# A change to a kernel

A Trainium2 kernel in Tile. Each change is traced through the code before it is run; then its result is given, and at the end why.

## The inputs

From the reference program:

~~~python
D_MODEL = 1024
BATCH = 1
SEQ = 1024
DEPTH = 2
N_META = 16
D_RNN = D_MODEL
LRU_HEADS = 16
LRU_HEAD_DIM = D_RNN // LRU_HEADS
CONV_A = 4
LRU_C = 8.0
D_CONV = D_MODEL
CONV_B = 3
N_GROUPS = 4
EXPERTS_PER_GROUP = 8
N_EXPERTS = N_GROUPS * EXPERTS_PER_GROUP
TOP_K = 2
D_EXPERT = D_MODEL // 2
BLK = 128
N_MIXERS = 2
N_A_LAYERS = (DEPTH + 1) // 2
N_B_LAYERS = DEPTH // 2
ALPHA = (2.0 * DEPTH) ** 0.25
BETA = (8.0 * DEPTH) ** -0.25
LN_EPS = 1e-5
kernel_name = "hybrid_rglru_shortconv_hmoe_deepnorm"
_drawn_inputs = setup_inputs
def setup_inputs(seed: int = 0) -> dict:
    key = jax.random.key(seed)
    ks = jax.random.split(key, 24)
    def nrm(k, shape, scale):
        return jax.random.normal(k, shape, jnp.float32) * scale
    u = jax.random.uniform(ks[10], (N_A_LAYERS, D_RNN), jnp.float32, 0.9, 0.999)
    a0 = u ** (1.0 / LRU_C)
    lru_lambda = jnp.log(a0) - jnp.log1p(-a0)
    return {
        "x": nrm(ks[0], (BATCH, SEQ, D_MODEL), 1.0),
        "meta_tokens": nrm(ks[1], (N_META, D_MODEL), 1.0),
        "lru_w_in": nrm(ks[2], (N_A_LAYERS, D_MODEL, 2 * D_RNN), D_MODEL ** -0.5),
        "lru_conv_w": nrm(ks[3], (N_A_LAYERS, CONV_A, D_RNN), CONV_A ** -0.5),
        "lru_conv_b": nrm(ks[4], (N_A_LAYERS, D_RNN), 0.01),
        "lru_w_a": nrm(ks[5], (N_A_LAYERS, LRU_HEADS, LRU_HEAD_DIM, LRU_HEAD_DIM), LRU_HEAD_DIM ** -0.5),
        "lru_b_a": nrm(ks[6], (N_A_LAYERS, D_RNN), 0.01),
        "lru_w_i": nrm(ks[7], (N_A_LAYERS, LRU_HEADS, LRU_HEAD_DIM, LRU_HEAD_DIM), LRU_HEAD_DIM ** -0.5),
        "lru_b_i": nrm(ks[8], (N_A_LAYERS, D_RNN), 0.01),
        "lru_lambda": lru_lambda,
        "lru_w_out": nrm(ks[9], (N_A_LAYERS, D_RNN, D_MODEL), BETA * D_RNN ** -0.5),
        "sc_w_in": nrm(ks[11], (N_B_LAYERS, D_MODEL, 3 * D_CONV), D_MODEL ** -0.5),
        "sc_conv_w": nrm(ks[12], (N_B_LAYERS, CONV_B, D_CONV), CONV_B ** -0.5),
        "sc_w_out": nrm(ks[13], (N_B_LAYERS, D_CONV, D_MODEL), BETA * D_CONV ** -0.5),
        "moe_w_group": nrm(ks[14], (DEPTH, D_MODEL, N_GROUPS), D_MODEL ** -0.5),
        "moe_b_group": nrm(ks[15], (DEPTH, N_GROUPS), 0.01),
        "moe_w_expert": nrm(ks[16], (DEPTH, D_MODEL, N_EXPERTS), D_MODEL ** -0.5),
        "moe_b_expert": nrm(ks[17], (DEPTH, N_GROUPS, EXPERTS_PER_GROUP), 0.01),
        "moe_w_gate": nrm(ks[18], (DEPTH, N_EXPERTS, D_MODEL, D_EXPERT), D_MODEL ** -0.5),
        "moe_w_up": nrm(ks[19], (DEPTH, N_EXPERTS, D_MODEL, D_EXPERT), D_MODEL ** -0.5),
        "moe_w_down": nrm(ks[20], (DEPTH, N_EXPERTS, D_EXPERT, D_MODEL), BETA * D_EXPERT ** -0.5),
        "ln_g": 1.0 + nrm(ks[21], (DEPTH, 2, D_MODEL), 0.02),
        "ln_b": nrm(ks[22], (DEPTH, 2, D_MODEL), 0.02),
    }
def setup_inputs(seed=0):
    import zlib
    import numpy as np
    out = dict(_drawn_inputs(seed))
    spreads = {}
    factors = {'meta_tokens': 2.791,
     'lru_conv_b': 3.072,
     'lru_b_a': 49.766,
     'lru_b_i': 52.925,
     'moe_b_group': 29.095,
     'moe_b_expert': 8.0}
    for name, (base, spread) in spreads.items():
        noise = np.random.default_rng([zlib.crc32(name.encode()), seed]).standard_normal(out[name].shape)
        drawn = base * np.exp(spread * noise) if base else spread * noise
        out[name] = __import__('jax').numpy.asarray(drawn.astype(out[name].dtype))
    for name, factor in factors.items():
        out[name] = (out[name] * factor).astype(out[name].dtype)
    return out
~~~

## The kernel

This version passes the check below. Parts that the changes do not touch are left out, as marked.

~~~python
import math
from contextlib import ExitStack
import concourse.bass as bass
import concourse.tile as tile
from concourse import mybir
from concourse.bass import ds
from concourse.masks import make_identity
from concourse._compat import with_exitstack
F32 = mybir.dt.float32
F32R = mybir.dt.float32r
BF = mybir.dt.bfloat16
I32 = mybir.dt.int32
AF = mybir.ActivationFunctionType
OP = mybir.AluOpType
AX = mybir.AxisListType
D = 1024
S = 1024
NM = 16
T = S + NM
KD = D // 128
NG = 4
NE = 32
F = 512
KF = F // 128
SLOT = 128
ALPHA = math.sqrt(2.0)
# ... lines 27 to 45 stand in the diff
def hybrid(ctx, tc, x, meta_tokens, lru_w_in, lru_conv_w, lru_conv_b, lru_w_a, lru_b_a, lru_w_i, lru_b_i,
           lru_lambda, lru_w_out, sc_w_in, sc_conv_w, sc_w_out, moe_w_group, moe_b_group, moe_w_expert,
           moe_b_expert, moe_w_gate, moe_w_up, moe_w_down, ln_g, ln_b, out, dbg=None, cap=SLOT, stop=None):
    nc = tc.nc
    dbg = dbg or {}
    NLV = -(-(S + 2) // SLOT) if cap == SLOT else -(-(S + 2 - cap) // SLOT) + 1
    NCOL = NLV * NE
    NOV = (2 * (S + 2)) // SLOT if cap == SLOT else 64
    cst = ctx.enter_context(tc.tile_pool(name="cst", bufs=1))
    pgs = ctx.enter_context(tc.tile_pool(name="pgs", bufs=1))
    sml = ctx.enter_context(tc.tile_pool(name="sml", bufs=2))
    psp = ctx.enter_context(tc.tile_pool(name="psp", bufs=1, space=bass.MemoryType.PSUM))
    drm = ctx.enter_context(tc.tile_pool(name="drm", bufs=1, space=bass.MemoryType.DRAM))
    ctx.enter_context(tc.manual_schedule())
    V, A, P, PE, SP = nc.vector, nc.scalar, nc.gpsimd, nc.tensor, nc.sync
    A_LIVE, B_LIVE, OUT_LIVE = NPAGES - 15, NPAGES - 9, NPAGES - 10
    live = [0]
    spacer = cst.tile([1, 1], F32, name="spacer")
    def page(dt=F32, name="pg"):
        live[0] += 1
        assert live[0] <= NPAGES, f"{live[0]} pages at {name}"
        return pgs.tile([128, PAGE], dt, name=name, tag="pg", bufs=NPAGES)
    def free(*ts):
        live[0] -= len(ts)
    def bank(name="bk"):
        return psp.tile([128, 512], F32, name=name, tag="bk", bufs=8)
    def f(ap):
        return ap.bitcast(F32)
    def split(src, hi, lo, eng=V):
        A.activation(hi, src, AF.Copy)
        eng.tensor_tensor(lo, src, f(hi), op=OP.subtract)
# ... lines 77 to 81 left out
        items.append(dict(src=src, shape=shape))
# ... lines 83 to 87 left out
    u2_it, u1_it, sc_it = {}, {}, {}
# ... lines 89 to 103 left out
        sc_it[c] = [item(wcol(sc_w_in[0], q * D + 128 * c, 128), (KD, 128)) for q in (2, 1, 0)]
    so_it = [item(wrow(sc_w_out[0], 128 * c, 1), (1, D)) for c in range(KD)]
# ... lines 106 to 108 left out
    def load_next():
        it = items[n_loaded[0]]
        k, n = it["shape"]
        it["raw"] = page(name="wraw")
        it["v"] = lambda t: t[:, :k * n].rearrange("p (k n) -> p k n", k=k)
        SP.dma_start(it["v"](it["raw"]), it["src"])
        n_loaded[0] += 1
    def split_next(eng):
# ... lines 117 to 126 stand in the diff
    def pump(maxlive):
        while live[0] < maxlive and n_loaded[0] < limit[0]:
            load_next()
    def need(i, ahead=1, eng=V):
        while n_split[0] <= min(i + ahead, limit[0] - 1):
            split_next(eng)
        return items[i]
    def drop(i):
# ... lines 135 to 142 stand in the diff
        if j == 8:
            SP.dma_start(xt[j][:NM, :D], meta_tokens)
        else:
            SP.dma_start(xt[j][:, :D], x[0, 128 * j:128 * j + 128, :])
    for j in (8, 0, 1):
        load_x(j)
    load_next()
# ... lines 150 to 158 stand in the diff
                    (48, lru_b_i[0].rearrange("(c p) -> c p", p=128)),
                    (56, lru_lambda[0].rearrange("(c p) -> c p", p=128)),
                    (64, sc_conv_w[0].rearrange("t (c p) -> (t c) p", p=128)),
                    (88, ln_g[0, 1].rearrange("(c p) -> c p", p=128)),
                    (96, ln_b[0, 1].rearrange("(c p) -> c p", p=128))):
        P.dma_start(par_r[r0:r0 + src.shape[0]], src)
    for w, src in enumerate((ln_g, ln_b)):
        for l in range(2):
            r0 = 16 * w + 8 * l
            P.dma_start(par_r2[r0:r0 + 8], src[l, 0].rearrange("(c p) -> c p", p=128))
    par = cst.tile([128, 136], F32, name="par")
    hb2 = cst.tile([128, 2, KD], F32, name="hb2")
    ecst = cst.tile([128, KD], F32, name="ecst")
# ... lines 172 to 202 stand in the diff
            r = cst.tile([128, 9, 2, 4], F32, name=f"rec{l}")
            V.memset(r, 0.0)
            ri = r.bitcast(I32)
            for w, st in ((0, 0), (1, rows)):
                if l == 0:
                    P.iota(ri[:, 0:1, :, w], pattern=[[0, 1], [st, 2]], base=S, channel_multiplier=1)
# ... lines 209 to 218 stand in the diff
            P.dma_start(b[:, NG:], bass.AP(tensor=be.tensor, offset=be.offset, ap=[[0, 128], [1, NE]]))
            rbias.append(b)
            tabs.append(drm.tile([SLOT * NCOL, 4], F32, name=f"tab{l}"))
            hdr.append(drm.tile([rows, D], F32, name=f"hd{l}"))
            ysd.append(drm.tile([2 * rows, D], F32, name=f"ys{l}"))
        dumm = page(name="dumm")
        P.memset(dumm[:, :512].bitcast(I32), BIG)
        P.memset(dumm[:, :512].rearrange("p (a w) -> p a w", w=4)[:, :, 2:4], 0.0)
        for l in range(2):
            for c0 in range(0, 4 * NCOL, 512):
                n = min(512, 4 * NCOL - c0)
                P.dma_start(tabs[l].rearrange("(s c) w -> s (c w)", s=SLOT)[:, c0:c0 + n], dumm[:, :n])
        free(dumm)
# ... lines 232 to 251 stand in the diff
        for i in range(2):
            V.bn_stats(st[:n, i], s[i][:n] if isinstance(s, list) else s[:n, 512 * i:512 * i + 512])
        mv = sml.tile([128, 2], F32, name="bnmv", bufs=4)
        V.bn_aggr(mv[:n], st[:n])
        ve = sml.tile([128, 1], F32, name="ve", bufs=4)
        V.tensor_scalar(ve[:n], mv[:n, 1:2], EPS, None, op0=OP.add)
        rs = sml.tile([128, 1], F32, name="rs", bufs=6)
        P.tensor_tensor(rs[:n], ve[:n], mhalf[:n], op=OP.pow)
        dst["mv"], dst["rs"] = mv, rs
    def ln_shift(d, n=128):
        nb = sml.tile([128, 1], F32, name="nb", bufs=6)
# ... lines 263 to 267 left out
    def ln_affine(s, h, e0, e1):
        e0.tensor_tensor(s[:, :D], s[:, :D], lnp["g"][:, :D], op=OP.mult)
        e1.tensor_tensor(h[:, :D], s[:, :D], lnp["b"][:, :D], op=OP.add)
# ... lines 271 to 274 left out
    def transposes(src):
        bks = []
        for a in range(2):
# ... lines 278 to 281 left out
            bks.append(bk)
        return bks
    def sm(shape, name, dt=F32, bufs=1):
        return sml.tile([128] + shape, dt, name=name, bufs=bufs)
    def route_logits(l, m, i, hT, st):
        if i == 0:
            st["lg"] = bank("lg")
# ... lines 289 to 302 stand in the diff
            return ap[:, :, None].to_broadcast([128, m, w])
        def row(ap, w):
            return ap[:, None, :w].to_broadcast([128, m, w])
        gm, gi, sg = sm([m], "gm"), sm([m], "gi"), sm([m], "sg")
        tg, c4, rg = sm([m, NG], "tg"), sm([m, NG], "c4"), sm([m, NG], "rg")
        em, tmp = sm([m, NE], "em"), sm([m, NE], "tmp")
        e4 = [128, m, NG, NE // NG]
        vals, dv = sm([2, m], "vals"), sm([2, m], "dv")
        oh, ix = sm([2, m, NE], "oh", bufs=2), sm([2, m], "ix", bufs=2)
# ... lines 312 to 323 left out
        V.tensor_reduce(gm, g4, axis=AX.X, op=OP.max)
        V.tensor_tensor(tg, g4, bc(gm, NG), op=OP.subtract)
        A.activation(tg, tg, AF.Tanh, scale=0.5)
        V.tensor_tensor(c4, g4, bc(gm, NG), op=OP.is_equal)
        V.scalar_tensor_tensor(c4, c4, -64.0, row(iota32b, NG), op0=OP.mult, op1=OP.add)
        V.tensor_reduce(gi, c4, axis=AX.X, op=OP.min)
        V.tensor_tensor(c4, row(iota32, NG), bc(gi, NG), op=OP.not_equal)
        V.scalar_tensor_tensor(em.rearrange("p m (g e) -> p m g e", g=NG), c4[:, :, :, None].to_broadcast(e4), -1e30,
                               L[:, :, NG:].rearrange("p m (g e) -> p m g e", g=NG), op0=OP.mult, op1=OP.add)
        for i in range(2):
# ... lines 334 to 344 left out
            V.tensor_reduce(ix[:, i], tmp, axis=AX.X, op=OP.min)
            next(gates, None)
            V.tensor_tensor(oh[:, i], row(iota32, NE), bc(ix[:, i], NE), op=OP.is_equal)
            if i == 0:
                V.scalar_tensor_tensor(em, oh[:, 0], -3e30, em, op0=OP.mult, op1=OP.add)
        M = sm([m, NE], "M", BF, bufs=2)
        V.tensor_tensor(M, oh[:, 0], oh[:, 1], op=OP.add)
# ... lines 352 to 364 stand in the diff
        for i in range(m):
            o = rk[:, NE * i:NE * i + NE]
            PE.matmul(o, tri, M[:, i], start=True, stop=prev is None and i == 0)
            for q in range(i):
# ... lines 369 to 374 stand in the diff
        for p in parts[2:]:
            V.tensor_tensor(acc, acc, p, op=OP.add)
        macc[l] = acc
        V.tensor_tensor(oh, oh, rk[:, None, :m * NE].rearrange("p i (m e) -> p i m e", m=m)
# ... lines 379 to 385 stand in the diff
        V.tensor_reduce(lv, lq, axis=AX.X, op=OP.add)
        if cap != SLOT:
            ge = sm([2, m], "gec")
            V.tensor_scalar(ge, lv, 1.0, float(SLOT - cap), op0=OP.is_ge, op1=OP.mult)
            V.tensor_tensor(r2, r2, ge, op=OP.add)
        V.scalar_tensor_tensor(r2, r2, float(NCOL), ix, op0=OP.mult, op1=OP.add)
        di = sm([2, m], "di", I32, bufs=2)
        V.scalar_tensor_tensor(di, lv, float(NE - SLOT * NCOL), r2, op0=OP.mult, op1=OP.add)
        for t, j in enumerate(tiles):
            n = 2 if j == META else 128
            for i in range(2):
                P.memset(spacer, 0.0)
                dm = P.indirect_dma_start(out=tabs[l], out_offset=bass.IndirectOffsetOnAxis(ap=di[:n, i, t:t + 1], axis=0),
                                          in_=recs[l][:n, pos + t, i, :], in_offset=None)
# ... lines 400 to 405 stand in the diff
        PE.matmul(cnt, ones, macc[l], start=True, stop=True)
# ... lines 407 to 413 stand in the diff
        nn = cst.tile([1, 1], I32, name=f"nn{l}")
        V.tensor_copy(nn, cum[0:1, NE - 1:NE])
        V.tensor_tensor(jj, nb, cum, op=OP.subtract)
        V.tensor_scalar(jj, jj, pcol, None, op0=OP.add)
        V.tensor_tensor(m2, jj, nb, op=OP.is_lt)
        V.scalar_tensor_tensor(m1, jj, 0.0, m2, op0=OP.is_ge, op1=OP.mult)
        V.tensor_tensor(m2, m1, iota32, op=OP.mult)
        V.scalar_tensor_tensor(m1, jj, 1.0, m1, op0=OP.add, op1=OP.mult)
        V.tensor_reduce(el[:, 0:1], m2, axis=AX.X, op=OP.add)
        V.tensor_reduce(el[:, 1:2], m1, axis=AX.X, op=OP.add)
        V.scalar_tensor_tensor(el[:, 1:2], el[:, 1:2], float(NE), el[:, 0:1], op0=OP.mult, op1=OP.add)
        for q in range(2):
            PE.matmul(tp[:, q], el[:, q:q + 1], ident[:, :NOV], start=True, stop=True)
        li = cst.tile([1, 2, NOV], I32, name=f"li{l}")
# ... lines 428 to 433 stand in the diff
            e = SP.value_load(li[0:1, 0, ds(i, 1)], min_val=0, max_val=NE - 1)
            col = SP.value_load(li[0:1, 1, ds(i, 1)], min_val=0, max_val=NCOL - 1)
# ... lines 436 to 448 stand in the diff
                nw[0] += 1
                SP.dma_start(wp, src)
                return wp
            xv = xT[:, :D].rearrange("p (k n) -> p k n", k=KD)
            tb2 = transposes(og)
            for a, bk in enumerate(tb2):
# ... lines 455 to 463 left out
            hb, hT = hp[:, :F], hp[:, F:2 * F]
# ... lines 465 to 470 left out
            for q in range(KF):
                wv = wload(moe_w_down[l, ds(e, 1), 128 * q:128 * q + 128, :].rearrange("o p n -> p o n"), 1)
                for a in range(2):
                    PE.matmul(tb2[a], hT[:, 128 * q:128 * q + 128], wv[:, 0, 512 * a:512 * a + 512],
                              start=q == 0, stop=q == KF - 1)
            for a in range(2):
# ... lines 477 to 488 stand in the diff
                                 in_offset=bass.IndirectOffsetOnAxis(ap=tv[:, e, 0:1], axis=0),
                                 bounds_check=rows - 1, oob_is_err=False)
        def xpose(e):
            xh, xl = page(F32R, "xh"), page(F32R, "xl")
            for a, bk in enumerate(transposes(xg[e % 2])):
                split(bk, xh[:, 512 * a:512 * a + 512], xl[:, 512 * a:512 * a + 512])
            X[e] = (xh, xl)
        def proj(e, its, bk, part=range(4)):
            xh, xl = X[e]
            for j in part:
                it = need(its[j], LEAD)
                for k in range(2):
                    kk = 2 * j + k
                    sl = slice(128 * kk, 128 * kk + 128)
                    PE.matmul(bk, xh[:, sl], it["h"][:, k], start=kk == 0, stop=False)
# ... lines 504 to 511 stand in the diff
            A.activation(hb, gb, AF.Silu)
            V.tensor_tensor(hb, hb, ub, op=OP.mult)
            HB[e] = hb
        def hpose(e):
            bk = bank("htr")
            hb = HB.pop(e)
            for q in range(KF):
                PE.transpose(bk[:, 128 * q:128 * q + 128], hb[:, 128 * q:128 * q + 128], ident)
            hp = page(F32R, "hp")
# ... lines 521 to 523 left out
        def down(e):
            hp = HB.pop(e)
            hh, hl = hp[:, :F], hp[:, F:2 * F]
            yb = [bank("yb") for _ in range(2)]
            for q in range(KF):
                it = need(down_it[l, e][q], LEAD)
                sl = slice(128 * q, 128 * q + 128)
                for st, w in ((hh, "h"), (hl, "h"), (hh, "l")):
                    for a in range(2):
# ... lines 533 to 558 stand in the diff
            if e > 0:
                hpose(e - 1)
            if e < NE:
# ... lines 562 to 564 left out
            if e < NE:
                if e + 1 < NE:
                    xpose(e + 1)
                    if e + 3 < NE:
                        gather(e + 3)
                ub = bank("ub")
# ... lines 571 to 579 stand in the diff
        for i, c_ in enumerate(cols):
            t = page(name="gb")
            v = t[:, :D].rearrange("p (k n) -> p k n", k=KD)
            V.tensor_copy(v, c_[:, :, None].to_broadcast([128, KD, 128]))
# ... lines 584 to 597 stand in the diff
        UNIT = 0.22
        seq = sum(BLOCKS[l], [])
        todo, clk, cnt = [], [0.0], [0]
        gs, res, nrm, hts, st, ys = {}, {}, {}, {}, {}, {}
        group = {j: r for r in ROUTES[l] for j in r}
        def at(t, fn, *args):
            cnt[0] += 1
            todo.append((t, cnt[0], fn, args))
# ... lines 606 to 619 left out
        def s1(j, halves=range(2)):
            for a in halves:
                sl = slice(512 * a, 512 * a + 512)
                V.scalar_tensor_tensor(res[j][:, sl], res[j][:, sl], ALPHA, ys[j][a], op0=OP.mult, op1=OP.add)
        def s2(j):
            nrm[j] = {}
# ... lines 626 to 637 stand in the diff
                hts[j] = page(name="hTr")
            for a in halves:
                bk = bank("tr")
                for i in range(4):
                    k = 4 * a + i
                    PE.transpose(bk[:, 128 * i:128 * i + 128], res[j][:, 128 * k:128 * k + 128], ident)
                A.activation(hts[j][:, 512 * a:512 * a + 512], bk, AF.Copy)
        def lg(j):
            r = group[j]
            route_logits(l, len(r), r.index(j), hts[j], st.setdefault(r[0], {}))
# ... lines 648 to 655 stand in the diff
            gsplit(*gs[j], gp[j], 0, cuts[0])
        need(its[0], 2, P)
        late = last_chunk()
        have = [0]
        def finish():
            for _ in late[have[0]]:
# ... lines 662 to 668 left out
        for bi, tiles in enumerate(BLOCKS[l]):
            last = bi == nb_ - 1
            for j in tiles:
                ys[j] = [bank("wo") for _ in range(2)]
            for a, k in [(a, k) for a in (("l", 0, 1) if last else ("",)) for k in range(KD)]:
                it = need(its[k], 3, P) if bi == 0 else items[its[k]]
# ... lines 675 to 704 left out
                for _ in range(4):
                    if bi == 0 and have[0] < len(late) and next(late[have[0]], None) is None:
                        finish()
                        break
                if not last and k == (KD - 1 if bi == 0 else 3):
                    for j in BLOCKS[l][bi + 1]:
                        whole(j)
# ... lines 712 to 718 stand in the diff
            for i, j in enumerate(tiles):
                t1 = t0 + 3.0 * i
                half = ([1],) if last else ()
                at(t1, s1, j, *half)
                at(t1 + 0.1, s2, j)
                at(t1 + 2.6, tr, j, *half)
                at(t1 + 4.0, s3, j)
                r = group[j]
# ... lines 727 to 749 stand in the diff
            for q in range(2):
                SP.dma_start(y[j][q][:n, :D], ysd[l][q * rows + 128 * j:q * rows + 128 * j + n, :])
            if j not in order:
                order[j] = load_h(l, j)
        def residual(j):
            n = nrow(j)
# ... lines 756 to 758 left out
        def pair(j):
# ... lines 760 to 772 left out
        def add(j):
            n = nrow(j)
            s = order[j][:n, :D]
            src = [s[:, :512], s[:, 512:]]
            if j in RESIDUALS[l]:
                src = [t[:n] for t in st[j]]
# ... lines 779 to 786 left out
        def norm(j):
            n = nrow(j)
            if j not in RESIDUALS[l]:
                ln_normal(order[j], st[j], n)
                return
            ln_shift(st[j], n)
            for h in range(2):
                A.activation(order[j][:n, 512 * h:512 * h + 512], st[j]["src"][h], AF.Identity, bias=st[j]["nb"][:n],
                             scale=st[j]["rs"][:n])
        def affine(j, dst):
# ... lines 797 to 802 left out
                V.scalar_tensor_tensor(order[j][:, sl], order[j][:, sl], st[j]["rs"], lnp["b"][:, sl],
                                       op0=OP.mult, op1=OP.add)
                SP.dma_start(dst[:, sl], order[j][:, sl])
        return load, pair, add, norm, affine, residual
    GRP = [(0, 272), (272, 656), (656, 1040)]
    xh = [page(F32R, "xTh") for _ in range(KD)]
    xl = [page(F32R, "xTl") for _ in range(KD)]
    def x_group(g, mid=None):
# ... lines 811 to 820 left out
        for j, _, _ in mem:
            free(xt[j])
    def in_proj(it, hh, hl, grps, bks):
        for k in range(KD):
            for st, mv in (("h", hh), ("h", hl), ("l", hh)):
                for g in grps:
                    a, b = GRP[g]
                    PE.matmul(bks[g][:, :b - a], it[st][:, k], mv[k][:, a:b],
                              start=k == 0 and st == "h" and mv is hh, stop=k == KD - 1 and st == "l")
    def params():
        bk = bank("par")
# ... lines 832 to 838 stand in the diff
        w1, w2, w3 = (cst.tile([128, KD], F32, name=f"sp{i}") for i in range(3))
        A.activation(w1, lam, AF.Abs)
        V.tensor_scalar(w1, w1, -1.0, None, op0=OP.mult)
        P.tensor_tensor(w2, ecst, w1, op=OP.pow)
        V.tensor_scalar(w1, w2, 2.0, None, op0=OP.add)
        V.reciprocal(w1, w1)
        V.tensor_tensor(w1, w1, w2, op=OP.mult)
        V.tensor_tensor(w2, w1, w1, op=OP.mult)
# ... lines 847 to 850 left out
        V.tensor_tensor(w3, w3, w1, op=OP.mult)
        V.tensor_scalar(w1, lam, -1.0, 0.0, op0=OP.mult, op1=OP.max)
        V.scalar_tensor_tensor(w3, w3, 2.0, w1, op0=OP.mult, op1=OP.add)
        V.tensor_scalar(w1, w3, 2.0, None, op0=OP.mult)
# ... lines 855 to 885 left out
    def lru_gate(c, b0, ch, cl):
        wh, wl = gw["ai"[b0]]
        sl = slice(128 * c, 128 * c + 128)
        bks = [bank("gt") for _ in GRP]
        for st, mv in ((wh, ch), (wh, cl), (wl, ch)):
# ... lines 891 to 934 left out
    for g in range(3):
# ... lines 936 to 942 left out
        in_proj(w1, xh, xl, [g], bb)
    drop(u2_it[0])
    drop(u1_it[0])
# ... lines 946 to 955 stand in the diff
                pass
    def chain(*gens):
        for g_ in gens:
            yield from g_
# ... lines 960 to 966 stand in the diff
        drop(u2_it[c + 1])
        u2 = lru_evac(c + 1, ba)
        for _ in range(min(c, 2)):
            next(small, None)
# ... lines 971 to 991 left out
    drain(small)
# ... lines 993 to 998 left out
        for nm in "ai":
# ... lines 1000 to 1006 left out
    def resid0(j, r):
# ... lines 1008 to 1010 left out
        else:
            SP.dma_start(r[:, :D], x[0, 128 * j:128 * j + 128, :])
    out_proj(0, gp, wo_it, resid0, [768, 896, D], last_chunk, sc_it[1][0] + 1)
    if "h1" in dbg:
        SP.dma_start(dbg["h1"], hdr[0])
        SP.dma_start(dbg["tab0"], tabs[0])
# ... lines 1017 to 1025 stand in the diff
        return
    GRP = [(0, 258), (258, 642), (642, 1026)]
    MEM = [[META, 0, 1], [2, 3, 4], [5, 6, 7]]
# ... lines 1029 to 1034 stand in the diff
            for it, bk in zip(ws, bks):
                for st, mv in (("h", hh), ("h", hl), ("l", hh)):
                    PE.matmul(bk[:, :hi_ - lo_], it[st][:, k], mv[k][:, lo_:hi_], start=k == 0 and st == "h" and mv is hh,
                              stop=k == KD - 1 and st == "l")
        for k in range(KD):
            bk = bank("htr")
# ... lines 1041 to 1051 left out
        if META in MEM[g]:
# ... lines 1053 to 1062 left out
    stores = list(range(8))
# ... lines 1064 to 1080 left out
    def sc_gate(c, bks):
        zc = zt.pop(c)
        for j in range(8):
            if c == 0:
                gp[j] = page(name="g")
            g = next(i for i, m in enumerate(MEM) if j in m)
            o = 2 + 128 * j - GRP[g][0]
            V.tensor_tensor(gp[j][:, 128 * c:128 * c + 128], zc[:, 128 * j:128 * j + 128], bks[g][:, o:o + 128],
                            op=OP.mult)
# ... lines 1090 to 1101 stand in the diff
        for (c, q), bk in zip(first, bks):
            sc_evac(c, q, g, bk)
            yield True
    parts = []
    def step(n):
        for _ in range(n):
# ... lines 1108 to 1114 stand in the diff
        if i < len(seq):
# ... lines 1116 to 1147 stand in the diff
            for _ in sc_gate(c, b_):
                pass
    def resid1(j, r):
# ... lines 1151 to 1158 stand in the diff
            affine(j, dst)
            free(order[j])
            return
        h = page(name="h")
# ... lines 1163 to 1169 stand in the diff
        if j == 1:
            load_ln(1, 1)
    for j in range(10):
        if j < 8:
            pair(j)
# ... lines 1175 to 1183 left out
def kernel(**inputs):
# ... lines 1185 to 1191 left out
    for name in _INS:
        a = _np.ascontiguousarray(inputs[name])
        arrays[f"in_{name}_dram"] = a
        args.append(nc.dram_tensor(f"in_{name}_dram", a.shape, _mybir.dt.from_np(a.dtype), kind="ExternalInput").ap())
    for i, (shape, dtype) in enumerate(_OUTS):
        dt = _mybir.dt.from_np(_np.dtype(dtype))
        args.append(nc.dram_tensor(f"out_{i}_dram", shape, dt, kind="ExternalOutput").ap())
# ... lines 1199 to 1202 left out
~~~

## The check

Each version is built for the chip and then run in the instruction-level simulator with its race detector on. The run must end, and the outputs must be finite and agree with the reference within bounds. A version can fail by a data race, a semaphore race, a deadlock, NaN or inf, wrong values, a read of memory that it has not written, or a refusal by the build. The simulator fills memory that was never written with NaN and refuses most reads of bytes that still belong to an earlier tile. Tile gives a tile its slot at its first write; tiles of one tag take their slots in the order in which the code first writes them, while other ready work may be reordered; a deadlock over slots is found when the kernel is built. The race detector takes semaphore waits and drains, with what follows from them, as order. Queue order serves between TensorE's matmuls and transposes, except in the row-tile case below; on another engine it does not order a compute instruction's write after an earlier compute instruction's read, whatever the distance. It also counts as data races, when nothing orders them, two engines on one PSUM bank and 32-partition quadrant, reads included; two matmuls from different row tiles of one tiling mode into one bank and quadrant; and two Pool instructions in which different Q7 cores both read or both write the same 16 partitions, the cores being counted from each operand's start partition. A wait on an engine's compute instruction covers its earlier compute instructions. Most reads of SBUF or PSUM bytes last written under another tensor's name are refused, padding included.

## Change 1, to the kernel above

~~~diff
--- before.py
+++ after.py
@@ -27,19 +27,19 @@
 EPS = 1e-5
 PAGE = 1040
 NPAGES = 45
+SPARE = 7
 BIG = 1 << 20
 META = 8
 BLOCKS = [[[META, 0, 1], [2], [3], [4], [5], [6], [7]], [[0, 1, 2], [3], [4], [5], [6], [7]]]
 ROUTES = [[[META, 0, 1], [2, 3], [4, 5], [6, 7]], [[0, 1, 2], [3, 4, 5], [6, 7]]]
-START = 5
-SKEW = 3
-LAG = 3
-STEP = (4, 0)
-AH0 = [[META, 0, 1, 2, 3], [4, 5]]
-AH1 = [range(8), []]
-RESIDUALS = [(META, 0, 1), (0, 1, 2, 3)]
-PAIRS = [(META, 0, 1), range(8)]
+AHEAD_H = [[META, 0, 1, 2, 3], range(8)]
+RESIDUALS = [(0, 1), (0, 1, 2, 3)]
+PAIRS = [(0, 1), range(8)]
 DIRECT = (6, 7)
+LASTL, PUMPL = -3, 38
+R0, R1 = 3, 2
+PRE = (1, 2)
+SEND = 9.0
 G0 = math.sqrt(2.0 / math.pi)
 G1 = G0 * 0.044715
 @with_exitstack
@@ -117,10 +117,9 @@
         if n_loaded[0] == n_split[0]:
             load_next()
         it = items[n_split[0]]
-        it["hi"], it["lo"] = page(F32R, "whi"), page(F32R, "wlo")
         w = it["shape"][0] * it["shape"][1]
+        it["hi"], it["lo"] = page(F32R, "whi"), it["raw"][:, :].bitcast(F32R)
         split(it["raw"][:, :w], it["hi"][:, :w], it["lo"][:, :w], eng)
-        free(it["raw"])
         it["h"], it["l"] = it["v"](it["hi"]), it["v"](it["lo"])
         n_split[0] += 1
     limit = [wo_it[-1] + 1]
@@ -135,8 +134,6 @@
         free(items[i]["hi"], items[i]["lo"])
     ident = cst.tile([128, 128], F32, name="ident")
     make_identity(nc, ident)
-    alpha = cst.tile([128, 128], F32, name="alpha")
-    V.tensor_scalar(alpha, ident, ALPHA, None, op0=OP.mult)
     xt = {}
     def load_x(j):
         xt[j] = page(name="xt")
@@ -150,9 +147,10 @@
     load_next()
     for j in range(2, 8):
         load_x(j)
-    par_pg = page(name="par_r")
-    par_r = par_pg[:104, :128]
-    par_r2 = par_pg[:32, 128:256]
+    yout = cst.tile([128, D], F32, name="yout")
+    xg = [cst.tile([128, D], F32, name=f"xg{i}") for i in range(2)]
+    par_r = yout[:104, :128]
+    par_r2 = yout[:32, 128:256]
     for r0, src in ((0, lru_conv_w[0].rearrange("t (c p) -> (t c) p", p=128)),
                     (32, lru_conv_b[0].rearrange("(c p) -> c p", p=128)),
                     (40, lru_b_a[0].rearrange("(c p) -> c p", p=128)),
@@ -172,31 +170,37 @@
     V.memset(ecst, math.e)
     mhalf = cst.tile([128, 1], F32, name="mhalf")
     V.memset(mhalf, -0.5)
-    gw, gw_raw = {}, []
-    recs, wr, rbias, tabs, hdr, ysd = [], [], [], [], [], []
+    gw = {}
+    recs, rbias, tabs, hdr, ysd = [], [], [], [], []
+    wr = cst.tile([128, KD, NG + NE], F32, name="wr")
+    tab = cst.tile([128, NE, 4], F32, name="tab")
     h2d = drm.tile([S, D], F32, name="h2d")
     iota32, iota32b, onef, vmask, pcol, lcol, thr = (cst.tile([128, n], F32, name=nm) for nm, n in
                                    (("iota32", NE), ("iota32b", NE), ("onef", NE), ("vmask", 1), ("pcol", 1), ("lcol", 1),
                                     ("thr", 16)))
-    tri, ones = (cst.tile([128, 128], BF, name=nm) for nm in ("tri", "ones"))
-    xg = [cst.tile([128, D], F32, name=f"xg{i}") for i in range(2)]
+    tri, ones, rank1 = (cst.tile([128, 128], BF, name=nm) for nm in ("tri", "ones", "rank1"))
+    idcol = cst.tile([128, 11], BF, name="idcol")
     wsum = [cst.tile([128, NG + NE], F32, name=f"ws{l}") for l in range(2)]
-    jpg = []
     def load_gates():
-        for nm, w in (("a", lru_w_a), ("i", lru_w_i)):
-            t = page(name="gwraw")
+        for t, w in zip(xg, (lru_w_a, lru_w_i)):
             P.memset(t[:, :D], 0.0)
             tv = t[:, :D].rearrange("p (c n) -> p c n", c=KD)
             for s in range(2):
                 P.dma_start(tv[64 * s:64 * s + 64, :, 64 * s:64 * s + 64],
                             w[0].rearrange("(c s) d e -> s d c e", s=2)[s])
-            gw_raw.append(t)
+    def load_router(l):
+        P.dma_start(wr[:, :, :NG], moe_w_group[l].rearrange("(k p) n -> p k n", p=128))
+        P.dma_start(wr[:, :, NG:], moe_w_expert[l].rearrange("(k p) n -> p k n", p=128))
     def small_constants():
+        load_router(0)
         P.iota(iota32, pattern=[[1, NE]], base=0, channel_multiplier=0, allow_small_or_imprecise_dtypes=True)
-        jpg.append(page(name="jp"))
-        jp = jpg[0][:, :128]
+        jp = yout[:, :128]
         P.iota(jp, pattern=[[1, 128]], base=0, channel_multiplier=-1, allow_small_or_imprecise_dtypes=True)
         V.memset(ones, 1.0)
+        P.iota(rank1, pattern=[[1, 128]], base=1, channel_multiplier=0, allow_small_or_imprecise_dtypes=True)
+        P.iota(idcol[:, :9], pattern=[[128, 9]], base=0, channel_multiplier=0, allow_small_or_imprecise_dtypes=True)
+        P.iota(idcol[:, 9:10], pattern=[[0, 1]], base=0, channel_multiplier=1, allow_small_or_imprecise_dtypes=True)
+        V.memset(idcol[:, 10:11], -float(BIG))
         P.iota(thr, pattern=[[SLOT, 16]], base=cap, channel_multiplier=0, allow_small_or_imprecise_dtypes=True)
         for l in range(2):
             rows = S + (2 if l == 0 else 0)
@@ -209,10 +213,6 @@
                 o = 1 - l
                 P.iota(ri[:, o:o + 8, :, w], pattern=[[128, 8], [st, 2]], base=0, channel_multiplier=1)
             recs.append(r)
-            w = cst.tile([128, KD, NG + NE], F32, name=f"wr{l}")
-            P.dma_start(w[:, :, :NG], moe_w_group[l].rearrange("(k p) n -> p k n", p=128))
-            P.dma_start(w[:, :, NG:], moe_w_expert[l].rearrange("(k p) n -> p k n", p=128))
-            wr.append(w)
             b = cst.tile([128, NG + NE], F32, name=f"rb{l}")
             bg, be = moe_b_group[l], moe_b_expert[l]
             P.dma_start(b[:, :NG], bass.AP(tensor=bg.tensor, offset=bg.offset, ap=[[0, 128], [1, NG]]))
@@ -232,20 +232,18 @@
         for t in xg:
             P.memset(t, 0.0)
     def late_constants():
-        jp = jpg[0]
+        jp = yout[:, :128]
         V.tensor_scalar(iota32b, iota32, 64.0, None, op0=OP.add)
         V.tensor_scalar(tri, jp[:, :128], 0.0, None, op0=OP.is_gt)
         V.tensor_scalar(vmask, jp[:, 0:1], -2.0, None, op0=OP.is_gt)
         V.tensor_scalar(pcol, jp[:, 0:1], -1.0, None, op0=OP.mult)
         V.tensor_scalar(lcol, jp[:, 0:1], -float(SLOT), float(cap), op0=OP.mult, op1=OP.add)
         V.memset(onef, 1.0)
-        free(jp)
     lnp = {}
     def load_ln(l, n):
-        for key, w in (("g", ln_g), ("b", ln_b)):
-            t = page(name="ln" + key)
+        for t, (key, w) in zip(xg, (("g", ln_g), ("b", ln_b))):
             src = w[l, n]
-            SP.dma_start(t[:, :D], bass.AP(tensor=src.tensor, offset=src.offset, ap=[[0, 128], [1, D]]))
+            SP.dma_start(t, bass.AP(tensor=src.tensor, offset=src.offset, ap=[[0, 128], [1, D]]))
             lnp[key] = t
     def ln_stats(s, dst, n=128):
         st = sml.tile([128, 2, 6], F32, name="bnst", bufs=3)
@@ -289,14 +287,14 @@
         v = hT[:, :D].rearrange("p (k n) -> p k n", k=KD)
         n = NG + NE
         for k in range(KD):
-            PE.matmul(st["lg"][:, n * i:n * i + n], v[:, k], wr[l][:, k, :], start=k == 0, stop=k == KD - 1)
+            PE.matmul(st["lg"][:, n * i:n * i + n], v[:, k], wr[:, k, :], start=k == 0, stop=k == KD - 1)
     def route_pick(l, m, pos, tiles, nrm, st):
         n = NG + NE
-        L, sh = sm([m, n], "L"), sm([m, n], "Lsh")
+        L = sm([m, n], "L")
         for i, j in enumerate(tiles):
-            V.scalar_tensor_tensor(sh[:, i], wsum[l], nrm[j]["nb"], rbias[l], op0=OP.mult, op1=OP.add)
+            V.scalar_tensor_tensor(L[:, i], wsum[l], nrm[j]["nb"], rbias[l], op0=OP.mult, op1=OP.add)
         for i, j in enumerate(tiles):
-            V.scalar_tensor_tensor(L[:, i], st["lg"][:, n * i:n * i + n], nrm[j]["rs"], sh[:, i],
+            V.scalar_tensor_tensor(L[:, i], st["lg"][:, n * i:n * i + n], nrm[j]["rs"], L[:, i],
                                    op0=OP.mult, op1=OP.add)
         g4 = L[:, :, :NG]
         def bc(ap, w):
@@ -352,13 +350,17 @@
         if META in tiles:
             i = tiles.index(META)
             V.tensor_scalar(M[:, i], M[:, i], vmask, None, op0=OP.mult)
-        st["M"] = M
+        m0 = sm([m], "m0", bufs=2)
+        V.tensor_copy(m0, M[:, :, 0])
+        st.update(M=M, m0=m0)
         V.tensor_scalar(dv, dv, 0.5, 0.5, op0=OP.mult, op1=OP.add)
         V.tensor_tensor(recs[l][:, pos:pos + m, :, 2].rearrange("p m i -> p i m"), dv,
                         sg[:, None, :].to_broadcast([128, 2, m]), op=OP.mult)
         st.update(oh=oh, ix=ix)
     scat = []
-    def route_send(l, m, pos, tiles, st):
+    slot0 = [cst.tile([128, 1], F32, name=f"slot0{l}") for l in range(2)]
+    row0 = cst.tile([128, 1], I32, name="row0")
+    def route_send(l, m, pos, tiles, st, early, mid, late):
         oh, ix, M = st["oh"], st["ix"], st["M"]
         rk = bank("rk")
         prev = macc.get(l)
@@ -369,6 +371,10 @@
                 PE.matmul(o, ones, M[:, q], start=False, stop=prev is None and q == i - 1)
             if prev is not None:
                 PE.matmul(o, ones, prev, start=False, stop=True)
+        q0 = sm([m], "q0", bufs=2)
+        V.scalar_tensor_tensor(q0, rk[:, :NE * m].rearrange("p (m e) -> p m e", m=m)[:, :, 0], 1.0, st["m0"],
+                               op0=OP.add, op1=OP.mult)
+        early(q0)
         acc = sm([NE], "macc", BF, bufs=2)
         parts = [M[:, i] for i in range(m)] + ([prev] if prev is not None else [])
         V.tensor_tensor(acc, parts[0], parts[1], op=OP.add)
@@ -379,7 +385,8 @@
                         .to_broadcast([128, 2, m, NE]), op=OP.mult)
         r2 = sm([2, m], "r2")
         V.tensor_reduce(r2, oh, axis=AX.X, op=OP.add)
-        lq = sm([2, m, 16], "lq")
+        mid(q0)
+        lq = sm([m, NE], "tmp").rearrange("p m (i q) -> p i m q", i=2)
         V.tensor_tensor(lq, r2[:, :, :, None].to_broadcast([128, 2, m, 16]),
                         thr[:, None, None, :].to_broadcast([128, 2, m, 16]), op=OP.is_ge)
         lv = sm([2, m], "lv")
@@ -400,6 +407,8 @@
                 for o in scat:
                     tc.declare_no_dep(dm.ins, o.ins, reason="rows of other slots")
                 scat.append(dm)
+            if t == 0:
+                late()
     def overflow_list(l):
         ps = bank("cnt")
         cnt, nbp, tp = ps[:, :NE], ps[:, NE:2 * NE], ps[0:1, 2 * NE:2 * NE + 2 * NOV].rearrange("p (a b) -> p a b", a=2)
@@ -407,7 +416,8 @@
         lev = sm([NE], "olev", BF)
         V.tensor_scalar(lev, cnt, lcol, None, op0=OP.is_gt)
         PE.matmul(nbp, ones, lev, start=True, stop=True)
-        nb, cum, jj, m1, m2 = (sm([NE], f"ov{i}") for i in range(5))
+        ov = sm([5, NE], "oh", bufs=2)
+        nb, cum, jj, m1, m2 = (ov[:, i] for i in range(5))
         el = sm([2], "oel")
         V.tensor_copy(nb, nbp)
         V.tensor_tensor_scan(cum, onef, nb, 0.0, op0=OP.mult, op1=OP.add)
@@ -428,6 +438,11 @@
         V.tensor_copy(li, tp)
         return li, nn
     over = {}
+    def gather0(l):
+        rows = S + (2 if l == 0 else 0)
+        P.indirect_dma_start(out=xg[0], out_offset=None, in_=hdr[l],
+                             in_offset=bass.IndirectOffsetOnAxis(ap=row0, axis=0),
+                             bounds_check=rows - 1, oob_is_err=False)
     def overflow(l, li, nn, rows):
         n = nc.values_load(nn[0:1, 0:1], min_val=0, max_val=NOV)
         with tc.For_i(0, n, 1) as i:
@@ -436,13 +451,13 @@
             tb = sm([4], "tbo")
             SP.dma_start(tb, tabs[l].rearrange("(s c) w -> s c w", s=SLOT)[:, ds(col, 1), :].rearrange("s c w -> s (c w)"))
             tbi = tb.bitcast(I32)
-            og = page(name="oxg")
-            P.memset(og[:, :D], 0.0)
+            og = xg[1]
+            P.memset(og, 0.0)
             P.indirect_dma_start(out=og[:, :D], out_offset=None, in_=hdr[l],
                                  in_offset=bass.IndirectOffsetOnAxis(ap=tbi[:, 0:1], axis=0),
                                  bounds_check=rows - 1, oob_is_err=False)
             xT, hp = page(name="oxT"), page(name="ohp")
-            ow = [page(name="ow") for _ in range(2)]
+            ow = [yout, page(name="ow")]
             nw = [0]
             def wload(src, k):
                 wp = ow[nw[0] % 2][:, :D].rearrange("p (k n) -> p k n", k=k)
@@ -477,12 +492,9 @@
                 V.tensor_scalar(og[:, 512 * a:512 * a + 512], tb2[a], tb[:, 2:3], None, op0=OP.mult)
             P.indirect_dma_start(out=ysd[l], out_offset=bass.IndirectOffsetOnAxis(ap=tbi[:, 1:2], axis=0),
                                  in_=og[:, :D], in_offset=None, bounds_check=2 * rows - 1, oob_is_err=False)
-            free(xT, hp, og, *ow)
-    def moe(l, rows, ahead):
-        tab = cst.tile([128, NE, 4], F32, name=f"tabs{l}")
+            free(xT, hp, ow[1])
+    def moe(l, rows, ahead, before):
         tv = tab.bitcast(I32)
-        SP.dma_start(tab.rearrange("p e w -> p (e w)"),
-                     tabs[l].rearrange("(s c) w -> s (c w)", s=SLOT)[:, :NE * 4])
         X = {}
         def gather(e):
             P.indirect_dma_start(out=xg[e % 2], out_offset=None, in_=hdr[l],
@@ -504,8 +516,9 @@
                     PE.matmul(bk, xl[:, sl], it["h"][:, k], start=False, stop=False)
                     PE.matmul(bk, xh[:, sl], it["l"][:, k], start=False, stop=kk == KD - 1)
                 drop(its[j])
-                pump(MOE_LIVE)
-        LEAD, MOE_LIVE = 3, NPAGES - 7
+                pump(room[0])
+        LEAD = 2
+        room = [NPAGES - R0]
         HB = {}
         def act(e, gb, ub):
             hb = sm([F], "hb")
@@ -533,26 +546,27 @@
                         PE.matmul(yb[a], st[:, sl], it[w][:, 0, 512 * a:512 * a + 512],
                                   start=q == 0 and st is hh and w == "h", stop=q == KF - 1 and w == "l")
                 drop(down_it[l, e][q])
-                pump(MOE_LIVE)
+                pump(room[0])
             free(hp)
-            y = page(name="y")
+            y = yout
             for a in range(2):
                 A.activation(y[:, 512 * a:512 * a + 512], yb[a], AF.Copy, scale=tab[:, e, 2:3])
             P.memset(spacer, 0.0)
             st = P.indirect_dma_start(out=ysd[l], out_offset=bass.IndirectOffsetOnAxis(ap=tv[:, e, 1:2], axis=0),
                                       in_=y[:, :D], in_offset=None, bounds_check=2 * rows - 1, oob_is_err=False)
-            free(y)
             for o in ysc:
                 tc.declare_no_dep(st.ins, o.ins, reason="rows of other slots")
             ysc.append(st)
-        gather(0)
         need(gate_it[l, 0][0], 1)
-        overflow(l, *over[l], rows)
+        SP.dma_start(tab.rearrange("p e w -> p (e w)"),
+                     tabs[l].rearrange("(s c) w -> s (c w)", s=SLOT)[:, :NE * 4])
         gather(1)
         xpose(0)
         gather(2)
-        pump(MOE_LIVE)
+        pump(room[0])
         for e in range(NE + 1):
+            if e == 1:
+                room[0] = NPAGES - R1
             if e < NE:
                 gb = bank("gb")
                 proj(e, gate_it[l, e], gb, range(3))
@@ -571,9 +585,10 @@
                 proj(e, up_it[l, e], ub)
                 free(*X.pop(e))
                 if e == NE - 1:
-                    ahead(SP)
+                    ahead()
                 act(e, gb, ub)
-        ahead(P)
+        before()
+        overflow(l, *over[l], rows)
     def router(l):
         n = NG + NE
         cols = [par[:, c0 + 8 * l:c0 + 8 * l + 8] for c0 in (104, 120)]
@@ -584,14 +599,14 @@
             yield
             bk = bank("rb")[:, :n]
             for k in range(KD):
-                PE.matmul(bk, v[:, k], wr[l][:, k, :], start=k == 0, stop=k == KD - 1)
+                PE.matmul(bk, v[:, k], wr[:, k, :], start=k == 0, stop=k == KD - 1)
             free(t)
             if i == 0:
                 V.tensor_copy(wsum[l], bk)
             else:
                 V.tensor_tensor(rbias[l], rbias[l], bk, op=OP.add)
             yield
-        V.tensor_tensor(wr[l], wr[l], cols[0][:, :, None].to_broadcast([128, KD, n]), op=OP.mult)
+        V.tensor_tensor(wr, wr, cols[0][:, :, None].to_broadcast([128, KD, n]), op=OP.mult)
     def gsplit(hi, lo, src, a, b):
         split(src[:, a:b], hi[:, a:b], lo[:, a:b])
     def out_proj(l, gp, its, resid, cuts, last_chunk, upto):
@@ -626,12 +641,12 @@
             ln_stats(res[j], nrm[j])
         def s3(j):
             ln_normal(res[j], nrm[j])
+            ln_affine(res[j], res[j], P, P)
             if j != seq[-1]:
-                s4(j, P)
-        def s4(j, eng):
-            ln_affine(res[j], res[j], eng, eng)
+                store(j, P)
+        def store(j, eng):
             n = 2 if j == META else 128
-            P.dma_start(hdr[l][128 * j:128 * j + n, :], res[j][:n, :D])
+            eng.dma_start(hdr[l][128 * j:128 * j + n, :], res[j][:n, :D])
             free(res[j])
         def tr(j, halves=range(2)):
             if j not in hts:
@@ -648,8 +663,43 @@
             free(hts[j])
         def pick(r):
             route_pick(l, len(r), seq.index(r[0]), r, nrm, st[r[0]])
+        def slots(q0, i):
+            H = sm([128], "H", BF)
+            V.tensor_scalar(H, rank1, q0[:, i:i + 1], None, op0=OP.is_equal)
+            return H
+        def rows(H, j, ids, beg, end):
+            for q, c_ in enumerate((j, 9, 10)):
+                PE.matmul(ids, H, idcol[:, c_:c_ + 1], start=beg and q == 0, stop=end and q == 2)
         def send(r):
-            route_send(l, len(r), seq.index(r[0]), r, st[r[0]])
+            hs, ids = {}, {}
+            def put(i):
+                hs[i] = slots(q0_[0], i)
+            def take(i):
+                o = bank("ids")[:, :1]
+                rows(hs[i], r[i], o, True, True)
+                V.tensor_tensor(slot0[l], slot0[l], o, op=OP.add)
+            def early(q0):
+                q0_.append(q0)
+                if r[-1] == seq[-1]:
+                    ids[0] = bank("ids")[:, :1]
+                    for i, j in enumerate(r):
+                        rows(slots(q0, i), j, ids[0], i == 0, i == len(r) - 1)
+            def mid(q0):
+                if r[-1] == seq[-1]:
+                    V.tensor_tensor(row0, slot0[l], ids[0], op=OP.add)
+            def late_():
+                if r[-1] == seq[-1]:
+                    gather0(l)
+            q0_ = []
+            if r[-1] == seq[-1]:
+                store(seq[-1], SP)
+                pump(PUMPL)
+            route_send(l, len(r), seq.index(r[0]), r, st[r[0]], early, mid, late_)
+            if r[-1] != seq[-1]:
+                for i in range(len(r)):
+                    at(clk[0] + 2 + 2 * i, put, i)
+                    at(clk[0] + 3.5 + 2 * i, take, i)
+        V.memset(slot0[l], float(BIG))
         first = BLOCKS[l][0]
         for j in first:
             gs[j] = (page(F32R, "gh"), page(F32R, "gl"))
@@ -712,7 +762,7 @@
                         fetch(j)
                 run(clk[0])
                 if bi:
-                    pump(OUT_LIVE)
+                    pump(OUT_LIVE - (LASTL if last else 0))
             for j in tiles:
                 free(*gs[j])
             t0 = clk[0]
@@ -727,23 +777,23 @@
                 at(t1 + 4.5, lg, j)
                 if j == r[-1]:
                     at(t1 + 6.0, pick, r)
-                    at(t1 + 12.0 + len(r), send, r)
-        pump(OUT_LIVE)
+                    at(t1 + SEND + len(r), send, r)
+        pump(OUT_LIVE - LASTL)
         run(1e9)
-        s4(seq[-1], V)
         over[l] = overflow_list(l)
-        free(lnp["g"], lnp["b"])
         scat.clear()
-        pump(NPAGES - 7)
+        pump(NPAGES - SPARE)
     def nrow(j):
         return 2 if j == META else 128
-    def load_h(l, j, eng=SP):
+    def load_h(l, j):
         t = page(name="hres")
-        eng.dma_start(t[:nrow(j), :D], hdr[l][128 * j:128 * j + nrow(j), :])
+        SP.dma_start(t[:nrow(j), :D], hdr[l][128 * j:128 * j + nrow(j), :])
         return t
     def combine(l, order):
         rows = S + (2 if l == 0 else 0)
         y, st = {}, {}
+        alpha = sm([F], "hb")[:, :128]
+        V.tensor_scalar(alpha, ident, ALPHA, None, op0=OP.mult)
         def load(j):
             n = nrow(j)
             y[j] = [page(name="cy") for _ in range(2)]
@@ -832,7 +882,6 @@
         PE.transpose(bk[:, :104], par_r, ident[:104, :104])
         PE.transpose(bk[:, 104:136], par_r2, ident[:32, :32])
         V.tensor_copy(par, bk[:, :136])
-        free(par_pg)
         V.tensor_scalar(hb2, par[:, 40:56].rearrange("p (a c) -> p a c", a=2), 0.5, None, op0=OP.mult)
     def softplus():
         lam = par[:, 56:64]
@@ -946,10 +995,9 @@
     need(u1_it[1], 0)
     u2 = lru_evac(0, ba)
     cv = lru_conv(0, *u2)
-    for nm, t in zip("ai", gw_raw):
+    for nm, t in zip("ai", xg):
         gw[nm] = (page(F32R, "gwh"), page(F32R, "gwl"))
         split(t[:, :D], gw[nm][0][:, :D], gw[nm][1][:, :D])
-        free(t)
     def drain(*gens):
         for g_ in gens:
             for _ in g_:
@@ -960,7 +1008,7 @@
     u1 = lru_gelu_evac(bb)
     drain(lru_gelu(*u1))
     small_constants()
-    small = chain(router(0), router(1))
+    small = router(0)
     for c in range(KD):
         ba = [bank("ip") for _ in GRP]
         in_proj(need(u2_it[c + 1], 2), xh, xl, range(3), ba)
@@ -1017,9 +1065,14 @@
     if stop == "mixA":
         return
     order = {}
-    def ahead(l, tiles, eng):
-        order.update((j, load_h(l, j, eng)) for j in tiles[eng is P])
-    moe(0, S + 2, lambda eng: ahead(0, AH0, eng))
+    def ahead(l):
+        order.update((j, load_h(l, j)) for j in AHEAD_H[l])
+    comb = []
+    def before(l):
+        comb.append(combine(l, order))
+        for j in RESIDUALS[l][:PRE[l]]:
+            comb[-1][-1](j)
+    moe(0, S + 2, lambda: ahead(0), lambda: before(0))
     if "ys0" in dbg:
         SP.dma_start(dbg["ys0"], ysd[0])
     if stop == "moe0":
@@ -1029,6 +1082,7 @@
     seq = sum(MEM, [])
     hh = [page(F32R, "hTh") for _ in range(KD)]
     hl = [page(F32R, "hTl") for _ in range(KD)]
+    LAG = 5
     def h_group(g, ws, bks):
         lo_, hi_ = GRP[g]
         def products(k):
@@ -1090,12 +1144,11 @@
             if j % 3 == 2:
                 yield True
         free(zc)
-    load, pair, add, norm, _, residual = combine(0, order)
-    for j in RESIDUALS[0]:
+    load, pair, add, norm, _, residual = comb.pop()
+    for j in RESIDUALS[0][PRE[0]:]:
         residual(j)
     first = [(0, 0), (0, 1), (1, 0)]
     ws = [need(sc_it[c][q], 0) for c, q in first]
-    bks = {}
     def h_part(g):
         bks = [bank("ip") for _ in first]
         yield from h_group(g, ws, bks)
@@ -1108,7 +1161,7 @@
             if parts and next(parts[0], None) is None:
                 parts.pop(0)
     AHEAD = 4
-    for i in range(len(seq) + SKEW):
+    for i in range(len(seq) + 3):
         for q in (range(AHEAD) if i == 0 else [i + AHEAD - 1]):
             if q < len(seq):
                 load(seq[q])
@@ -1116,32 +1169,35 @@
             pair(seq[i])
         if 2 <= i < len(seq) + 2:
             add(seq[i - 2])
-        step(STEP[0])
-        if SKEW <= i < len(seq) + SKEW:
-            norm(seq[i - SKEW])
-        step(STEP[1])
-        if i >= START and (i - START) % 3 == 0 and (i - START) // 3 < 3:
-            parts.append(h_part((i - START) // 3))
+        step(5)
+        if i >= 3:
+            norm(seq[i - 3])
+        if i >= len(seq):
+            limit[0] = so_it[-1] + 1
+            pump(NPAGES - 8)
+        if i >= 5 and i % 3 == 2:
+            parts.append(h_part(i // 3 - 1))
     step(99)
     load_ln(0, 1)
-    limit[0] = so_it[-1] + 1
     for c, q in first:
         drop(sc_it[c][q])
+    load_router(1)
+    small = router(1)
     for c in range(KD):
         for q in range(3):
             if (c, q) not in first:
                 b_ = [bank("ip") for _ in GRP]
-                in_proj(need(sc_it[c][q]), hh, hl, range(3), b_)
+                in_proj(need(sc_it[c][q], 2 if c == 0 else 1), hh, hl, range(3), b_)
                 drop(sc_it[c][q])
                 for g in range(3):
                     sc_evac(c, q, g, b_[g])
             if q == 1:
                 sc_conv(c)
+            if c:
+                next(small, None)
             pump(B_LIVE - (8 if c < 2 else 0))
             if stores:
                 h_store(stores.pop(0))
-                if not stores:
-                    free(lnp["g"], lnp["b"])
         if c == KD - 1:
             free(*hh, *hl)
         else:
@@ -1151,8 +1207,8 @@
         SP.dma_start(r[:, :D], h2d[128 * j:128 * j + 128, :])
     out_proj(1, gp, so_it, resid1, [896, D], lambda: [sc_gate(KD - 1, b_)], len(items))
     order = {}
-    moe(1, S, lambda eng: ahead(1, AH1, eng))
-    load, pair, add, norm, affine, residual = combine(1, order)
+    moe(1, S, lambda: ahead(1), lambda: before(1))
+    load, pair, add, norm, affine, residual = comb.pop()
     def last(j):
         dst = out[0, 128 * j:128 * j + 128, :]
         if j in DIRECT:
@@ -1163,7 +1219,7 @@
         ln_affine(order[j], h, V, P)
         SP.dma_start(dst, h[:, :D])
         free(order[j], h)
-    for j in RESIDUALS[1]:
+    for j in RESIDUALS[1][PRE[1]:]:
         residual(j)
     for j in range(8):
         load(j)
~~~

### Trace

1. The hunks, in order.
   - Constants: `RESIDUALS` and `PAIRS` change; the `R0`/`R1` room values and `SEND` are new.
   - `split_next`: `lo` is written in place over `raw`.
   - `alpha` moves into `combine`, under tag `hb`.
   - `yout` (cst, [128,1024]) serves as `par_r`, `jp`, expert output and overflow weights.
   - `xg` also serves raw gate weights, `lnp` and the overflow input.
   - `wr` and `tab` become single tiles.
   - `route_pick`/`route_send` gain `m0`, `q0`, `H`, the `ids` banks, `slot0` and `row0`. `lq` takes tag `tmp`, and the overflow scratch takes tag `oh`.
   - `gather0` replaces `gather(0)`.
   - `overflow` runs last, after `before()`.
   - `store` replaces `s4`. `router(1)` and `load_router(1)` move to the second mixer, and the combine loop is rescheduled.

2. Split in place. `A.activation(hi, src, AF.Copy)` reads raw, then `eng.tensor_tensor(lo, src, f(hi))` writes raw's own bytes with identical indexing. `lo` is a bitcast of the same tile, so no name changes. `free(hi, lo)` counts two pages for the two allocated (raw, hi). The count balances.

3. `yout` as parameters. Rows 0..103 come from blocks ending at 32, 40, 48, 56, 64, 88, 96 and 104. `PE.transpose(bk[:, :104], par_r, ...)` reads exactly these. `small_constants` then writes `jp` into columns 0..127. Does `params` come first? Its call is left out, but `router(0)` and the gates need `par`, and any order in the code is tracked because it is one tile. `late_constants` reads `jp` before the first expert output overwrites it, since `tri` is needed in routing.

4. `xg` as gates and `lnp`. `load_gates` zeroes and fills both tiles, the split reads them, then `small_constants` zeroes them. `load_ln` fills g and b. The `load_ln(0, 0)` call is left out. Does `gather0` overwrite g too early? The last tile's `s3` is queued at t1+4.0 and the last `send` at t1+9+2 or later, so every `ln_affine` precedes it in code. Rows skipped as out of bounds keep finite scale or bias values, and their outputs are skipped by the scatter as well.

5. Slot arithmetic. `q0 = (rk+1)*m0`, with `rk` the exclusive rank for expert 0, is 1..128 for the first 128 tokens and 0 elsewhere. `H` compares it with `rank1` = 1..128, exact in bf16. `rows` adds 128*j, then p, then -2^20, all exact in bf16 and in fp32 sums. `slot0` starts at 2^20, so a filled slot gets 128j+p and an empty slot stays out of bounds. For META, j=8 gives 1024+p, matching `hdr[l][128*j...]`, and `vmask` leaves p below 2. The table places rank r of level 0 at slot r, the same token. `row0` is int32 from exact floats.

6. Operand legality. `q0` has one PSUM input (`rk`) and one SBUF input. `row0` and `take` likewise add SBUF to one PSUM bank. `ids` is [128,1] with bf16 operands. In the last group `start` is set only at i=0, q=0 and `stop` only at the end, in a bank of its own.

7. Tag `H` has one buffer: could a second `H` be written between `put` and its `take`? Within a group the times are 2, 3.5, 4, 5.5, 6, 7.5 after the send. If one unit is one 512-column matmul, a block is about 10.6. Groups are two or three blocks apart, so the puts of [4,5], at about 11+2 to 11+5.5 past tile 5, are over before the last send near 32. For layer 1, [3,4,5] ends near 19.5, also earlier. The body of `run` is left out, but time order gives this sequence.

8. Banks with early residuals. In layer 1 `PRE` is 2, so residuals 0 and 1 presumably hold four banks (the body of `residual` is left out) while overflow runs. Overflow takes two transpose banks, then gate and up, which makes eight. Any later hidden-transpose bank can follow release of gate/up, whose readers stand earlier. In layer 0 only two are held.

9. Pages in `moe`, with a limit of 45. At e≥1 the pump stops at 43. Taking the left-out lines as the last gate part, then `down`: `hpose` gives 44, one split 45, drop 43. Each `down` step goes 44, 42, 43, and freeing hp gives 42. `xpose(e+1)` gives 44, the first up split 45, drop 43, and freeing X ends at 41. At e=0 the cap is 42; `xpose(1)` gives 44 and a split 45. The assert holds at exactly 45. At the tail, weights run out under `limit`, so five or eight `hres` pages and three overflow pages fit.

10. `alpha` in tag `hb`. `combine` is created in `before`, after the last `act` and `hpose`. The next `hb` is in the next `moe`, after all layer-0 residuals. No reader stands after its successor. `comb[-1][-1]` is `residual`, last in the returned tuple, and `order` already holds tiles 0 and 1. The closures see the rebound `order` for layer 1.

11. Overflow last. It reads `li`, `nn` (cst, per layer), `tabs` and `hdr`. `og = xg[1]` is zeroed in the loop after the last gather. `yout` as `ow[0]` waits for the last scatter's read. `ysd` loads come later, in `load`. The no-dependency declarations on `ysd` cover only scatters among expert scatters; `yout` keeps its own ordering between the scatter's read and the next activation's write.

12. Routers. `load_router(1)` writes `wr` after layer 0's logits. `router(1)` needs five calls of `next`, and `if c: next(small, None)` sits in the q loop, giving 21. `wr` is scaled before `out_proj(1)`. `tab` is loaded per layer after its scatters and before `gather(1)`.

13. Scratch. `lq` reads 32 elements as 2×16, which fits `tmp`. `ov` needs 160 floats against `oh`'s 192. `L` is updated in place at equal indices.

14. Combine loop. `i >= 5 and i % 3 == 2` gives i=5, 8, 11, parts 0, 1, 2, as before. META now takes the non-residual path with n=2; its left-out lines carry `n`.

15. Space per partition, 32-byte padding. Pages are 45×4160 = 187200. Added: `yout` 4096, `rank1` 256, `idcol` 32, `slot0`/`row0` 96, `H` 256, `q0`/`m0` 128, total 4864. Removed: one `wr` 1152, one `tab` 512, `alpha` 512, `sh` 448, `lq` 384, `ov` 640, total 3648. Net growth is 1216. The visible former constants (about 15900) and small tiles (about 8290) with pages make about 211390, and growth takes that to about 212600 against the ≈208 KiB that the Trainium skill's SBUF page gives as usable. It fits by about two hundred bytes, though left-out allocations are not counted.

16. Weighing. No race, stale read or wrong index follows from the printed lines. The riskiest new access is `gather0` into `xg[0]` while it holds the norm scale; `at(t1 + SEND + len(r), send, r)` against `at(t1 + 4.0, s3, j)` closes it. The remaining doubt is space and page counts. The forecast is a pass.

Verdict before the run: it passes the check (chance of passing: 73 in 100).

### Result

The version deadlocked.

~~~text
DeadlockException: Deadlock detected!
Tile tr_18617 (needed by I-18578, BassTileLoopBlock from kernel.py::448) is waiting for a slot of tag 'bk' of pool 'psp' (bufs=8); only 4 of that tag's slots are held (by cb_18556, cb_18557, cb_18560, cb_18561), but this control-flow block can't start until as many are free as its body uses.
If the tiles on a line above must be live at the same time, raise bufs= for their tag or give some of them another tag.
  line 1255, in kernel: with _tile.TileContext(nc) as tc:
~~~

## Trying a fix

The loop block, `I-18578`, cannot start: of the 8 slots of tag `bk` the tiles `cb_18556`, `cb_18557`, `cb_18560` and `cb_18561` hold 4, and its body, in which `tr_18617` waits, needs more than the 4 left. The change runs `before()` ahead of `overflow(l, *over[l], rows)`. `PRE = (1, 2)` puts one residual there in layer 0 and two in layer 1; their readers stand in `combine`'s later steps. The two pairs are likely the two banks of each layer 1 residual, as `add` takes two sources per tile. Step 8 counted eight banks in use, but the block takes its full need at once. Layer 0's earlier block draws no complaint with likely 6 free. A repair can leave layer 1 as many. Lowering `PRE[1]` keeps the early residual and the overflow last.

~~~diff
--- before.py
+++ after.py
@@ -39,5 +39,5 @@
 LASTL, PUMPL = -3, 38
 R0, R1 = 3, 2
-PRE = (1, 2)
+PRE = (1, 1)
 SEND = 9.0
 G0 = math.sqrt(2.0 / math.pi)
~~~

Layer 1 now enters its overflow block with likely two banks held and six free, as layer 0 does. Residual 1 is built afterwards through `RESIDUALS[1][PRE[1]:]`, so all four still exist before the loads, and no page or byte is added. If the body needs seven banks, layer 0 would have stopped first. The weight against it is the close space total and whatever race the build failure hid in the shared `xg` and `yout`. Chance of passing: 77 in 100.

The patched version was refused by the build.

~~~text
DOES NOT COMPILE: [INTERNAL_ERROR] [NCC_INLA001] Unhandled exception with message: === BIR verification failed ===
Reason: Instruction output is consumed by FP32r matmult I-217 but is not rounded to FP32r
Instruction: I-84
Opcode: DMACopy
Instruction Source: (DMACopy: I-84)Source Kernel "kernel:"File "kernel.py",line 114
Output index: 0
Argument AP:
Access Pattern: [[1040,128],[128,8],[1,128]]
Offset: 0
Memory Location: {wraw_83}@SB<0,209472>(128x4160)#Internal DebugInfo: <wraw_83||[128, 1040]>
[cut]
~~~

### A second try, on top of the first

The first fault is gone: the build gets past the slots, and a second fault that it hid now shows. The text is cut after the location. `I-84`, the weight load of kernel line 114, writes `wraw_83`, and FP32r matmul `I-217` reads that memory without rounding by that writer. The change set this off with `it["raw"][:, :].bitcast(F32R)`: the low half has `raw`'s name, so the load counts as its producer although `split` rewrites it. Step 2 took one name as harmless. The low half needs its own F32R page, and `raw` is freed after the split. A split then peaks one page higher. Step 9's count reaches 45 already, so `R0`, `R1` and the new pump in the combine loop must each leave one more page. Gate weights already use separate pages.

~~~diff
--- before.py
+++ after.py
@@ -38,5 +38,5 @@
 DIRECT = (6, 7)
 LASTL, PUMPL = -3, 38
-R0, R1 = 3, 2
+R0, R1 = 4, 3
 PRE = (1, 1)
 SEND = 9.0
@@ -119,6 +119,7 @@
         it = items[n_split[0]]
         w = it["shape"][0] * it["shape"][1]
-        it["hi"], it["lo"] = page(F32R, "whi"), it["raw"][:, :].bitcast(F32R)
+        it["hi"], it["lo"] = page(F32R, "whi"), page(F32R, "wlo")
         split(it["raw"][:, :w], it["hi"][:, :w], it["lo"][:, :w], eng)
+        free(it["raw"])
         it["h"], it["l"] = it["v"](it["hi"]), it["v"](it["lo"])
         n_split[0] += 1
@@ -1175,5 +1176,5 @@
         if i >= len(seq):
             limit[0] = so_it[-1] + 1
-            pump(NPAGES - 8)
+            pump(NPAGES - 9)
         if i >= 5 and i % 3 == 2:
             parts.append(h_part(i // 3 - 1))
~~~

Every FP32r weight operand now has rounding writers only. With caps 42 and 41, the peaks after `hpose` and `xpose` are 42+1+2 and 41+2+2, both 45. Steady counts after a split are unchanged and no byte is added. The mixers return to the three-page split of the starting kernel, with fewer other pages live. Left-out lines could still push one count to 46, and a race behind the build failures remains possible. Chance of passing: 77 in 100.

The patched version passed the check.

The pass confirms both repairs for the check, though the patched version was not run on a chip. They cure the faults and give up one early residual in layer 1, the in-place split and one page of preload headroom. "must each leave one more page" is too strong: step 9's count bears on `R0` and `R1`, partly through left-out lines. The lower combine pump was a guess and was not tested alone. The banks per residual also rest on left-out lines.

## Why change 1 failed

Two rules decide the case. The first is, as the first message puts it for tag `bk`, that this control-flow block can't start until as many slots are free as its body uses. The loop in `overflow` takes two banks in `transposes(og)`, and the left-out lines likely take three more, for gate, up and the hidden transposes.

That wait cannot end. The early residuals are read in `add`, called only after `moe` returns, on `ysd` rows that the loop may still scatter. In the starting kernel `overflow` stood before the experts and the residuals were opened after `moe`, so no residual was open across the loop.

The second rule comes from the build's refusal: an instruction like the load `I-84`, whose output an FP32r matmul consumes, has to round it. A load into the same memory location is counted as such a producer, even where a later instruction rewrites the bytes. The starting kernel kept the loaded weights in a page that only `split` read, and gave both halves F32R pages of their own.

On a chip. The build stops while the instructions are being ordered, so no program exists and nothing reaches a chip.

The trace in hindsight. Step 8 found the place and the four banks, then closed with "Any later hidden-transpose bank can follow release of gate/up, whose readers stand earlier." That left out that the block can't start until as many slots are free as its body uses. Four held plus the two transposes and, on the likely count of the left-out lines, gate, up and one hidden transpose make nine against `bufs=8`.

Step 2 checked the in-place split for indexing, tile name and page count, and did not ask which instructions write the location that an FP32r matmul reads. Keeping one name brought the load in as an unrounded producer. Step 9's page counts were built on that split; with a separate low page each split peaks one page higher.

Step 11 followed the moved call only for its SBUF and DRAM data, and did not ask who holds PSUM across it. Step 5's "0 elsewhere" is also inexact: a token of expert 0 beyond the first 128 gets 129 or more, which matches no entry of `rank1` either, so nothing follows from it. Step 16 named `gather0` as the riskiest access and left banks and operand rounding out of its doubts. Step 12's 21 calls and step 13's 160 against 192 floats recount correctly.

To carry over. When a change moves a Tile loop or opens PSUM tiles before it, add the tiles held across the loop to the slots of that tag that its body uses, and compare with `bufs`; a slot released inside the body may not lower that number. When a tile becomes an FP32r matmul operand, check that each load from a kernel input and each copy or arithmetic instruction writing its memory location rounds to FP32r.
